# A change to a kernel

A Trainium2 kernel in raw Bass. Each change is traced through the code before it is run; then its result is given, and at the end why.

## The inputs

From the reference program:

~~~python
D_MODEL = 1024
BATCH = 1
SEQ = 1024
DEPTH = 1
D_MIX = D_MODEL
HEAD_DIM = 64
D_HYENA = D_MIX // 2
D_FOURIER = D_MIX - D_HYENA
N_HYENA_HEADS = D_HYENA // HEAD_DIM
N_FOURIER_GROUPS = D_FOURIER // HEAD_DIM
N_MIX_HEADS = N_HYENA_HEADS + N_FOURIER_GROUPS
D_IN_PROJ = 3 * D_HYENA + D_FOURIER
SHORT_CONV = 3
FILTER_EMB = 33
FILTER_BANDS = (FILTER_EMB - 1) // 2
FILTER_ORDER = 64
N_INNER_MLPS = 2
DECAY_FAST_PCT = 0.3
DECAY_SLOW_PCT = 1.5
DECAY_TARGET = 1e-2
N_GROUPS = 4
EXPERTS_PER_GROUP = 8
N_EXPERTS = N_GROUPS * EXPERTS_PER_GROUP
TOP_K = 2
D_EXPERT = D_MODEL // 2
MOE_BLOCK = 128
EPS = 1e-6
CHUNK = 64
BAND_CHUNKS = 9
ATTN_HEADS = 8
ATTN_WIDTH = ATTN_HEADS * HEAD_DIM
POOL_WINDOWS = (2, 4, 8, 16)
POOL_GROUPS = len(POOL_WINDOWS)
POOL_WIDTH = D_MODEL // 2
POOL_GROUP_DIM = POOL_WIDTH // POOL_GROUPS
MAX_REL_DIST = 256
N_REL = 2 * MAX_REL_DIST + 1
D_FF = 2816
CONV_WIDTH = 3
N_BRANCH = 2
_drawn_inputs = setup_inputs
def setup_inputs(seed=0):
    out = dict(first_inputs(seed))
    for name, value in second_inputs(seed + 1).items():
        if name != "x":
            out[name + "_2"] = value
    return out
def setup_inputs(seed=0):
    import zlib
    import numpy as np
    out = dict(_drawn_inputs(seed))
    spreads = {}
    factors = {'f_b_in': 3.695,
     'f_freq': 3.945,
     'b_group': 5.377,
     'b_router': 4.203,
     'b_gate_2': 8.0,
     'rel_bias_2': 6.346,
     'conv_b_2': 6.838}
    for name, (base, spread) in spreads.items():
        noise = np.random.default_rng([zlib.crc32(name.encode()), seed]).standard_normal(out[name].shape)
        drawn = base * np.exp(spread * noise) if base else spread * noise
        out[name] = jnp.asarray(drawn.astype(out[name].dtype))
    for name, factor in factors.items():
        out[name] = (out[name] * factor).astype(out[name].dtype)
    return out
~~~

## The kernel

This version passes the check below. Parts that the changes do not touch are left out, as marked.

~~~python
from contextlib import ExitStack, contextmanager
import numpy as np
import concourse.bass as bass
from concourse import mybir
ALU = mybir.AluOpType
ACT = mybir.ActivationFunctionType
AX_X = mybir.AxisListType.X
F32 = mybir.dt.float32
I32 = mybir.dt.int32
F32R = mybir.dt.float32r
P = 128
SEQ = 1024
# ... lines 13 to 19 left out
HEAD = 64
# ... lines 21 to 56 left out
ATT = HEADS * HEAD
CHUNK = 64
BAND = 9 * CHUNK
KEYS = BAND + CHUNK
# ... lines 61 to 65 left out
FT = D_FF // P
# ... lines 67 to 81 left out
    at, n = COLS[name]
# ... lines 83 to 86 left out
        self.sem = sem
# ... lines 88 to 98 left out
def keep_clock(nc, m, out, n):
    for _ in range(n):
        nc.tensor.matmul(out, m.ident[:], m.ones[:], start=True, stop=True)
# ... lines 102 to 114 left out
    def load(self, engine, s, use, source, first=False):
# ... lines 116 to 118 left out
    def high(self, act, s, use, first=False):
# ... lines 120 to 133 left out
        def sb(part, shape):
            return mem.enter_context(nc.sbuf_tensor(f"{name}_{part}", shape, F32R))
# ... lines 136 to 210 left out
def project_first(nc, m, A, hT, filt):
    with ExitStack() as mem:
        sem = m.sem
        S = 2
# ... lines 215 to 242 left out
        block = mem.enter_context(nc.Block())
# ... lines 244 to 281 left out
        def _(pe):
# ... lines 283 to 322 left out
            for t in range(TT):
# ... lines 324 to 326 left out
                for k in range(KT):
                    last = nc.tensor.transpose(turn_ps[t % 2][:, k, :], scaled[:, t % 2, k * P:(k + 1) * P], m.ident[:])
# ... lines 329 to 331 left out
            for c in range(COUNT):
# ... lines 333 to 342 left out
                if c == SIZE_AFTER:
                    pe.wait_ge(filt.size_step, 2 * 2 * JT + 1)
                    for n in range(HT):
                        last = nc.tensor.matmul(filter_ps[:, 0, n:n + 1], filt.size[:, n * P:(n + 1) * P], m.ones[:, 0:1],
# ... lines 347 to 349 left out
        def _(act):
            def leave(t):
                act.wait_ge(full_done, t + 1)
                nc.scalar.activation(hT[0][:, :, t * P:(t + 1) * P], full[:, t % 2, :, :], ACT.Copy).then_inc(high_done, 1)
            act.wait_ge(m.eps_set, 1)
            for t in range(TT):
# ... lines 356 to 360 left out
                nc.scalar.activation(rms[:, t:t + 1], sums[:, t:t + 1], ACT.Sqrt, bias=m.eps[:], scale=1.0 / D) \
# ... lines 362 to 364 left out
                if t >= 2:
                    leave(t - 2)
            leave(TT - 2)
            ring.high(act, 1, 0, first=True)
            leave(TT - 1)
            for c in range(COUNT):
# ... lines 371 to 373 left out
                if c < 3 * HT:
                    if c >= 2 * HT + 2:
                        act.wait_ge(proj_out, c - 1)
                    nc.scalar.activation(tile_target(c).rearrange("p (h c) -> p h c", h=2), ps[:, c % PAIRS, :, :],
                                         ACT.Identity, bias=col(m.params, "conv_b", c),
                                         scale=col(m.params, "conv_w", 3 * HT + c)).then_inc(centre, 1)
# ... lines 380 to 390 left out
        def _(pool):
            nc.gpsimd.memset(m.ident[:], 0.0).then_inc(m.consts_set, 1)
            nc.gpsimd.memset(m.ones[:], 1.0).then_inc(m.consts_set, 1)
            pool.wait_ge(m.consts_set, 2)
            nc.gpsimd.affine_select(out=m.ident[:], in_=m.ident[:], compare_op=ALU.not_equal, fill=1.0, base=0,
                                    pattern=[[-1, P]], channel_multiplier=1).then_inc(m.consts_set, 1)
            nc.gpsimd.memset(filt.size[:], 0.0).then_inc(filt.size_step, 1)
            for t in range(TT):
                pool.wait_ge(high_done, t + 1)
                here = slice(t * P, (t + 1) * P)
                nc.gpsimd.tensor_tensor(hT[1][:, :, here], full[:, t % 2, :, :], hT[0][:, :, here].bitcast(F32),
                                        ALU.subtract).then_inc(out_done, 1)
            for n in range(2 * JT):
                pool.wait_ge(filt.abs_done, n + 1)
                for way in range(2):
                    pool.wait_ge(filt.size_step, 2 * n + way + 1)
                    nc.gpsimd.tensor_tensor(filt.size[:], filt.size[:], filt.sizes[:, n % 2, way, :], ALU.add) \
                        .then_inc(filt.size_step, 1)
        @block.vector
        def _(dve):
            def turn_out(t):
# ... lines 412 to 415 left out
                scale = m.params[:, at:at + KT].unsqueeze(2).to_broadcast([P, KT, P])
                nc.vector.tensor_tensor(full[:, t % 2, :, :], turn_ps[t % 2], scale, ALU.mult).then_inc(full_done, 1)
# ... lines 418 to 450 left out
            for t in range(TT):
                dve.wait_ge(rms_done, t + 1)
                nc.vector.reciprocal(rstd[:, t:t + 1], rms[:, t:t + 1]).then_inc(rstd_done, 1)
# ... lines 454 to 463 left out
            for c in range(COUNT):
# ... lines 465 to 468 left out
                if c >= 3 * HT:
# ... lines 470 to 473 left out
                    if c == SIZE_AFTER + 1:
                        dve.wait_ge(filt.size_mm, 1)
                        at, n = COLS["f_bias"]
                        nc.vector.reciprocal(m.inv_size[:], filter_ps[:, 0, 0:HT])
# ... lines 478 to 497 left out
def transform_mixes(nc, m, A, filt):
    with ExitStack() as mem:
        def sb(name, shape, dt=F32):
            return mem.enter_context(nc.sbuf_tensor(name, shape, dt))
        sem = m.sem
        SLOTS = 4
# ... lines 504 to 514 left out
        V = flat.rearrange("p (g r f c) -> p g r f c", g=2, r=4, c=BANK)
# ... lines 516 to 546 left out
        block = mem.enter_context(nc.Block())
# ... lines 548 to 564 left out
        def _(sp):
            for n in range(N_TILES):
                if n >= SLOTS:
                    sp.wait_ge(tab_used, n - SLOTS + 1)
                sp.dma_start(place(n), table_tile(n)).then_inc(tab_in[n % SLOTS], 16)
                if n >= BACK + 2:
                    if n == BACK + 2:
                        sp.wait_ge(v_done, 2)
                    load_w_out(sp, n - (BACK + 2))
                if n == 1:
                    sp.dma_start(pair[:], A["pair_table"].rearrange("p t c -> p (t c)")).then_inc(pair_in, 16)
            for k in range(N_TILES - (BACK + 2), KT):
                load_w_out(sp, k)
        @block.tensor
        def _(pe):
# ... lines 580 to 615 left out
            for n in range(2 * JT):
                if n >= 4:
                    pe.wait_ge(z_kept, n - 3)
                for c in range(HT):
                    at = BANK * (n % 2) + residue(n)
                    last = nc.tensor.transpose(ps[:, n % 4, c * P:(c + 1) * P],
                                               m.zT[:, c, at:BANK * (n % 2 + 1):4], m.ident[:])
# ... lines 623 to 669 left out
            for c in range(HT):
                for par in range(2):
                    nc.tensor.matmul(ps[:, 2 * c + par, :].rearrange("p (s i) -> p s i", s=2), m.ident[:], of_parity(m.zT, c, par),
# ... lines 673 to 688 left out
        def _(act):
# ... lines 690 to 704 left out
            for trig, data in enumerate((lag_sum, lag_dif)):
                nc.scalar.activation(lag_neg[:, trig, :, :], data[:, 2 * JT - 2:2 * JT, :], ACT.Copy, scale=-1.0) \
# ... lines 707 to 718 left out
            for i in range(2):
                nc.scalar.activation(mids[:, i, :], ps[:, 4, 0:HT], ACT.Copy, scale=float((1 - 2 * i) / np.sqrt(SEQ * HEAD))).then_inc(mid_kept, 1)
# ... lines 721 to 729 left out
        def _(pool):
            given = m.mixT[:, HT:2 * HT, :]
            pool.wait_ge(U_done, 1)
            nc.gpsimd.tensor_copy(folded[:, 0, :, 0, 0:1], given[:, :, 0:1])
            nc.gpsimd.memset(folded[:, 1, :, 0, 0:1], 0.0)
            for trig, op in enumerate((ALU.add, ALU.subtract)):
                last = nc.gpsimd.tensor_tensor(folded[:, trig, :, 0, 1:QUART], given[:, :, 2:HALF:2],
                                               given[:, :, SEQ - 2:HALF:-2], op)
            last.then_inc(fold_done, 1)
            for trig, op in enumerate((ALU.add, ALU.subtract)):
                last = nc.gpsimd.tensor_tensor(folded[:, trig, :, 1, :], given[:, :, 1:HALF:2],
                                               given[:, :, SEQ - 1:HALF:-2], op)
            last.then_inc(fold_done, 1)
            pool.wait_ge(z_turned, 2 * JT)
            for c in range(HT):
                nc.gpsimd.tensor_scalar(m.zT[:, c, :], m.zT[:, c, :], m.bias_size[:, c:c + 1], None, ALU.mult) \
                    .then_inc(bias_done, 1)
        @block.vector
        def _(dve):
# ... lines 749 to 791 left out
            for f in range(2):
                filtered(f)
                filtered(f + 2)
                spread = V[:, :, :, f, :].rearrange("p g r c -> p (g r) c")
                nc.vector.tensor_tensor(spread[:, 0:7:6, :], U[:, :, 0, f, :], U[:, :, 0, f + 2, :], ALU.add)
                nc.vector.tensor_tensor(spread[:, 2:5:2, :], U[:, :, 0, f, :], U[:, :, 0, f + 2, :], ALU.subtract)
# ... lines 798 to 813 left out
def head_norm_route(nc, m, A):
    with ExitStack() as mem:
        def sb(name, shape, dt=F32):
            return mem.enter_context(nc.sbuf_tensor(name, shape, dt))
        sem = m.sem
        router = m.router
        NH = D // HEAD
        pick = sb("head_pick", [P, KT, NH])
        spread = sb("head_spread", [NH, KT, P])
# ... lines 823 to 851 left out
        spread_done = sem("head_spread_done")
# ... lines 853 to 876 left out
        block = mem.enter_context(nc.Block())
        @block.sync
        def _(sp):
            sp.dma_start(pick[:], A["head_pick"]).then_inc(tables_in, 16)
            sp.dma_start(spread[:], A["head_spread"]).then_inc(tables_in, 16)
            for t in range(TT):
                sp.dma_start(m.res[:, t, :], A["x"][0, t * P:(t + 1) * P, :]).then_inc(m.x_in, 16)
            router.load(sp, A)
            sp.wait_ge(w_rest_done, KT)
            sp.dma_start(g_row, A["norm2_g"].to_broadcast([P, D])).then_inc(g_in, 16)
            for t in range(TT):
                sp.wait_ge(scaled_done, t + 1)
                sp.dma_start(m.hn_dram[t * P:(t + 1) * P, :], scaled[:, t % 2, :]).then_inc(stored[t % 2], 16)
                sp.dma_start(m.mixed_dram[t * P:(t + 1) * P, :], m.res[:, t, :]).then_inc(res_stored, 16)
            for s in range(2):
                sp.wait_ge(stored[s], 16 * TT // 2)
            sp.wait_ge(res_stored, 16 * TT)
        @block.gpsimd
        def _(pool):
            nc.gpsimd.memset(router.w[:], 0.0).then_inc(router.blank, 1)
            for c in range(KT):
                if c >= 2:
                    pool.wait_ge(mean_mm[1], c - 1)
                nc.gpsimd.tensor_tensor(sq[:, 2 + c % 2, :], m.mixT[:, c, BANK:SEQ], m.mixT[:, c, BANK:SEQ], ALU.mult) \
                    .then_inc(squared[1], 1)
        @block.tensor
        def _(pe):
# ... lines 904 to 931 left out
            def turn(t):
# ... lines 933 to 935 left out
                for k in range(KT):
                    last = nc.tensor.transpose(ps_t[:, k // 4, k % 4 * P:(k % 4 + 1) * P], scaled[:, t % 2, k * P:(k + 1) * P],
                                               m.ident[:])
# ... lines 939 to 960 left out
            pe.wait_ge(spread_done, 1)
# ... lines 962 to 979 left out
        def _(act):
# ... lines 981 to 998 left out
            def norm(t):
# ... lines 1000 to 1006 left out
                nc.scalar.activation(rms[:, t:t + 1], sums[:, t:t + 1], ACT.Sqrt, bias=m.eps[:], scale=1.0 / D) \
# ... lines 1008 to 1027 left out
            nc.scalar.activation(spread_r[:], spread[:], ACT.Copy).then_inc(spread_done, 1)
# ... lines 1029 to 1050 left out
        def _(dve):
# ... lines 1052 to 1055 left out
            def head_rstd(h):
                dve.wait_ge(rms_done, h + 1)
                nc.vector.reciprocal(rstd[:], rstd[:]).then_inc(rstd_done, 1)
# ... lines 1059 to 1076 left out
            def norm(t):
                dve.wait_ge(tile_rms, t + 1)
                nc.vector.reciprocal(norm_rstd[:, t:t + 1], rms[:, t:t + 1]).then_inc(tile_rstd, 1)
# ... lines 1080 to 1088 left out
            nc.vector.tensor_tensor(router_pick[:], m.ident[:, 0:NL], m.ident[:, P // 2:P // 2 + NL], ALU.add) \
# ... lines 1090 to 1124 left out
        def sb(name, shape, dt=F32):
            return mem.enter_context(nc.sbuf_tensor(name, shape, dt))
        self.b = sb("router_b", [P, NL])
        self.before = sb("before", [P, P])
# ... lines 1129 to 1196 left out
class Rows:
    SLOTS = 3
# ... lines 1199 to 1206 left out
def route(nc, m, A, router, weights, rows):
    with ExitStack() as mem:
        def sb(name, shape, dt=F32):
            return mem.enter_context(nc.sbuf_tensor(name, shape, dt))
        sem = m.sem
        before, idx, limits, ps = router.before, router.idx, router.limits, router.ps
# ... lines 1213 to 1226 left out
        both = sb("both", [P, TT, EXPERTS])
        earlier = sb("earlier", [P, TT + 1, EXPERTS])
# ... lines 1229 to 1258 left out
        block = mem.enter_context(nc.Block())
        @block.sync
        def _(sp):
            for n in range(RAW_SLOTS):
                weights.load(sp, n)
        @block.tensor
        def _(pe):
            pe.wait_ge(pairs_done, 1)
            nc.tensor.matmul(ps[:, 1, 0:(TT + 1) * EXPERTS], m.ones[:], earlier[:].rearrange("p t e -> p (t e)"),
                             start=True, stop=False)
            last = nc.tensor.matmul(ps[:, 1, 0:TT * EXPERTS], before[:], both[:].rearrange("p t e -> p (t e)"),
                                    start=False, stop=True)
            last.then_inc(rank_mm, 1)
            pe.wait_ge(places_done, 1)
            for slot in range(2):
                for t in range(TT):
                    last = nc.tensor.matmul(ps[0:CAP, 0, 0:BLOCKS], at_row[:, slot, t, :], in_block[:, slot, t, :],
                                            start=(slot == 0 and t == 0), stop=(slot == 1 and t == TT - 1))
            last.then_inc(list_mm, 1)
        @block.gpsimd
        def _(pool):
            nc.gpsimd.memset(rows.data[:], 0.0).then_inc(rows.blank, 1)
            pool.wait_ge(rows.blank, 1)
            pool.wait_ge(ids_done, 1)
            rows.take(pool, 0, m.row_ids[:, 0:1])
            pool.sem_inc(gather_begun, 1)
        @block.scalar
        def _(act):
            act.wait_ge(gdiff_done, 1)
            nc.scalar.activation(gexp[:], gdiff[:], ACT.Exp).then_inc(gexp_done, 1)
            act.wait_ge(diff_done, 1)
            nc.scalar.activation(ratio[:], diff[:], ACT.Exp).then_inc(ratio_done, 1)
            for n in range(SPLIT_SLOTS - 1):
                weights.high(act, n)
        @block.vector
        def _(dve):
# ... lines 1295 to 1315 left out
            step(nc.vector.reciprocal(pg[:], pg[:]))
# ... lines 1317 to 1351 left out
            step(nc.vector.tensor_tensor_scan(incl[:], m.ones[:, 0:EXPERTS], n_over[:], 0.0, ALU.mult, ALU.add))
# ... lines 1353 to 1381 left out
            step(nc.vector.reciprocal(diff[:], diff[:]))
# ... lines 1383 to 1400 left out
def experts(nc, m, A, weights, taken):
    with ExitStack() as mem:
        def sb(name, shape, dt=F32):
            return mem.enter_context(nc.sbuf_tensor(name, shape, dt))
        sem = m.sem
        S = 2
        R = taken.SLOTS
# ... lines 1408 to 1438 left out
        block = mem.enter_context(nc.Block())
        def turn_rows(pe, s):
            for k in range(KT):
                last = nc.tensor.transpose(ps_x[:, k, 0:CAP], rows[:, s, k * P:(k + 1) * P], m.ident[0:CAP, 0:CAP])
            last.then_inc(x_turned, 1)
        def turn_hidden(pe):
            for f in range(FE):
                last = nc.tensor.transpose(ps_hid[:, f, 0:CAP], hid[:, f * P:(f + 1) * P], m.ident[0:CAP, 0:CAP])
# ... lines 1447 to 1516 left out
        def _(pool):
            def gather(b):
                pool.wait_ge(x_turned, b - R + 1)
                taken.take(pool, b % R, m.row_ids[:, b:b + 1])
# ... lines 1521 to 1524 left out
            for b in range(1, R):
                taken.take(pool, b, m.row_ids[:, b:b + 1])
            count = over_count(pool)
            for b in range(EXPERTS):
                if b + R < EXPERTS:
                    gather(b + R)
# ... lines 1531 to 1545 left out
        def _(pe):
            def turn(b):
                pe.wait_ge(rows_in[b % R], 16 * (b // R + 1))
                if b:
                    pe.wait_ge(x_rest_done, b)
                turn_rows(pe, b % R)
# ... lines 1552 to 1589 left out
            def over(j):
                pe.wait_ge(rows_in[0], (j + (len(range(0, EXPERTS, R)) + 1)) * 16)
# ... lines 1592 to 1733 left out
def project_second(nc, m, A, hT):
    with ExitStack() as mem:
        sem = m.sem
        S = 4
# ... lines 1738 to 1747 left out
        squares, final_row, gamma_row, gamma_cols = (m.attT[:, i, :] for i in range(4))
# ... lines 1749 to 1775 left out
        pooled = m.attT
# ... lines 1777 to 1783 left out
        block = mem.enter_context(nc.Block())
# ... lines 1785 to 1839 left out
        def _(pe):
# ... lines 1841 to 1855 left out
            for k in range(KT):
                last = nc.tensor.transpose(ps[:, 0, k // 4, k % 4 * P:(k % 4 + 1) * P], gamma_cols[:, k * P:(k + 1) * P], m.ident[:])
            last.then_inc(row_turned, 1)
            for t in range(TT):
# ... lines 1860 to 1862 left out
                for k in range(KT):
                    last = nc.tensor.transpose(turn_ps(t)[:, k // 4, k % 4, :], scaled[:, t % 2, k * P:(k + 1) * P], m.ident[:])
# ... lines 1865 to 1914 left out
        def _(act):
            def square(n, t):
# ... lines 1917 to 1919 left out
                nc.scalar.activation(rms[n][:, t:t + 1], totals[n][:, t:t + 1], ACT.Sqrt, bias=m.eps[:], scale=1.0 / D) \
# ... lines 1921 to 1939 left out
            for j, (kind, c) in enumerate(jobs):
# ... lines 1941 to 1954 left out
                if j < EARLY:
                    for half in range(2):
                        last = nc.scalar.activation(out[:, half * BANK:(half + 1) * BANK], bank(j, half), ACT.Copy,
                                                    scale=HEAD ** -0.5 if kind == "q" else 1.0)
                    last.then_inc(job_out, 1)
                elif out is not None:
                    nc.scalar.activation(out.rearrange("p (h c) -> p h c", h=2), ps[:, j % 4, :, :], ACT.Copy,
                                         scale=HEAD ** -0.5 if kind == "q" else 1.0).then_inc(job_out, 1)
# ... lines 1963 to 1990 left out
        def _(dve):
# ... lines 1992 to 1998 left out
                                                   op0=ALU.mult, op1=ALU.add).then_inc((half_summed, summed)[slot], 1)
            def inverse(n, t):
                dve.wait_ge(rms_done[n], t + 1)
                nc.vector.reciprocal(rstd[n][:, t:t + 1], rms[n][:, t:t + 1]).then_inc(rstd_done[n], 1)
                dve.wait_ge(rstd_done[n], t + 1)
            def final_norm(t):
                if t == 0:
                    dve.wait_ge(final_in, 16)
                inverse(0, t)
                nc.vector.scalar_tensor_tensor(out=m.res[:, t, :], in0=m.res[:, t, :], scalar=rstd[0][:, t:t + 1],
                                               in1=final_row, op0=ALU.mult, op1=ALU.mult).then_inc(normed, 1)
            def next_norm(t):
                if t == 0:
                    dve.wait_ge(row_done, 1)
                inverse(1, t)
                if t >= 2:
                    dve.wait_ge(turned, t - 1)
                nc.vector.scalar_tensor_tensor(out=scaled[:, t % 2, :], in0=m.res[:, t, :], scalar=rstd[1][:, t:t + 1],
                                               in1=gamma_row, op0=ALU.mult, op1=ALU.mult).then_inc(scaled_done, 1)
            def leave(t):
                dve.wait_ge(high_done, t + 1)
                nc.vector.tensor_tensor(tile_of(hT[1], t), turn_ps(t), tile_of(hT[0], t).bitcast(F32), ALU.subtract) \
                    .then_inc(out_done, 1)
            at, _ = COLS["norm_mix_pre_2"]
            nc.vector.tensor_copy(gamma_cols.rearrange("p (k c) -> p k c", k=KT),
                                  m.params[:, at:at + KT].unsqueeze(2).to_broadcast([P, KT, P])).then_inc(cols_done, 1)
            for t in range(TT + 2):
                if 1 <= t <= TT:
                    final_norm(t - 1)
                if t == 1:
                    ring.rest(dve, 0, 0)
                if t < TT:
                    put_together(t)
                if 1 <= t <= TT:
                    next_norm(t - 1)
                if t >= 2:
                    leave(t - 2)
                if 2 <= t <= EARLY:
                    ring.rest(dve, t - 1, 0)
            dve.wait_ge(others_kept, 16 * (TT - 2))
            for a in (u, sums):
                last = nc.vector.memset(a[:, :, 0:PAD], 0.0)
            last.then_inc(padded, 1)
            split, pooled_next = S, 0
            for j, (kind, c) in enumerate(jobs):
                if kind != "g":
                    if split < NW:
                        ring.rest(dve, split % S, split // S)
                        split += 1
                    if pooled_next < HT and J["u", pooled_next] < j:
                        g = pooled_next
                        dve.wait_ge(window, WINDOW_STEPS[g])
                        nc.vector.scalar_tensor_tensor(out=pooled[:, g, :], in0=sums[:, g % 2, PAD:],
                                                       scalar=1.0 / WINDOWS[g], in1=u[:, g % 2, PAD:], op0=ALU.mult,
                                                       op1=ALU.subtract).then_inc(pooled_done, 1)
                        pooled_next += 1
                else:
                    job_done(dve, j)
                    dve.wait_ge(job_out, j)
                    nc.vector.tensor_scalar(m.poolT[:, c, :].rearrange("p (h c) -> p h c", h=2), ps[:, j % 4, :, :],
                                            col(m.params, "pool_scale_2", c), None, ALU.mult).then_inc(job_out, 1)
            while split < NW:
                ring.rest(dve, split % S, split // S)
                split += 1
            n = NW - 1
            dve.wait_ge(ring.used[n % S], n // S + 1)
            for t in range(1, TT, 2):
                nc.vector.tensor_copy(m.v[:, t, :], ps[:, t // 2, t % 2, :])
WINDOW_STEPS = [sum(i + 2 for i in range(g + 1)) for g in range(HT)]
def band_attention(nc, m, A):
    with ExitStack() as mem:
        def sb(name, shape, dt=F32):
            return mem.enter_context(nc.sbuf_tensor(name, shape, dt))
        sem = m.sem
        R = 3
        ITEMS = [(i, c) for i in reversed(range(TT)) for c in range(HT)]
        N = len(ITEMS)
        score = sb("score", [P, R, 2, KEYS])
        top = sb("top_score", [P, N, 2])
        ntop = sb("neg_top", [P, N, 2])
# ... lines 2079 to 2086 stand in the diff
        score_mm = sem("score_mm")
        score_out = sem("score_out")
        ntop_done = sem("ntop_done")
        exp_done = sem("exp_done")
# ... lines 2091 to 2098 stand in the diff
        def key_tiles(i):
            return min(i + 1, KEY_TILES)
        @block.sync
        def _(sp):
            for s in range(2):
                at = (4 * ATT // P + s * KT) * P
                sp.dma_start(m.gates_raw[s], A["w_in_2"][0].rearrange("(k p) n -> p k n", p=P)[:, :, at:at + P]) \
                    .then_inc(m.gates_in[s], 16)
        PER_BANK = BANK // P
        def copies(n):
            return -(-2 * key_tiles(ITEMS[n][0]) // PER_BANK)
        def copies_before(n):
            return sum(copies(i) for i in range(n))
        @block.tensor
        def _(pe):
            def scores(n):
                i, c = ITEMS[n]
                width = key_tiles(i) * P
                first_key = (i + 1) * P - width
                if n:
                    pe.wait_ge(score_out, 2 * n)
                for at in range(0, width, BANK):
                    n_keys = min(BANK, width - at)
                    for h in range(2):
                        rows = slice(HEAD * h, HEAD * (h + 1))
                        last = nc.tensor.matmul(ps_s[:, h, at:at + n_keys], m.qT[rows, c, i * P:(i + 1) * P],
                                                m.kT[rows, c, first_key + at:first_key + at + n_keys],
                                                start=True, stop=True)
                last.then_inc(score_mm, 1)
            def turn(n):
                nk = key_tiles(ITEMS[n][0])
# ... lines 2130 to 2136 stand in the diff
                    if at % PER_BANK == PER_BANK - 1 or at == 2 * nk - 1:
                        last.then_inc(turned, 1)
            def values(n):
# ... lines 2140 to 2156 stand in the diff
                if 1 <= n <= N:
                    turn(n - 1)
                if n >= 2:
                    values(n - 2)
        @block.scalar
        def _(act):
            def exponent(n, h):
                width = key_tiles(ITEMS[n][0]) * P
                act.wait_ge(ntop_done, 2 * n + h + 1)
                nc.scalar.activation(score[:, n % R, h, 0:width], score[:, n % R, h, 0:width], ACT.Exp,
                                     bias=ntop[:, n, h:h + 1], accum_out=total[:, n, h:h + 1]).then_inc(exp_done, 1)
            def leave(n, b):
                tiles = slice(b * PER_BANK, min((b + 1) * PER_BANK, 2 * key_tiles(ITEMS[n][0])))
                act.wait_ge(turned, copies_before(n) + b + 1)
                if n >= 2:
                    act.wait_ge(pv_mm, n - 1)
                nc.scalar.activation(probT[:, n % 2, tiles, :].rearrange("p j q -> p (j q)"),
                                     ps_p[:, tiles.start * P:tiles.stop * P], ACT.Copy).then_inc(probT_done, 1)
            for n in range(N + 1):
                for h in range(2):
                    if n:
                        for b in range(copies(n - 1)):
                            if min(b, 1) == h:
# ... lines 2180 to 2196 stand in the diff
                    i, c = ITEMS[n]
                    width = key_tiles(i) * P
                    dve.wait_ge(score_mm, n + 1)
                    for h in range(2):
                        if n >= R:
                            dve.wait_ge(turned, copies_before(n - R + 1))
                        scored(nc, score[:, n % R, h, 0:width], ps_s[:, h, 0:width], m.bias[:, 2 * c + h, KEYS - width:KEYS],
                               top[:, n, h:h + 1]).then_inc(score_out, 1)
# ... lines 2205 to 2220 stand in the diff
    with ExitStack() as mem:
        def sb(name, shape, dt=F32):
            return mem.enter_context(nc.sbuf_tensor(name, shape, dt))
        sem = m.sem
        S = 2
        place = [m.res[:, i, :] for i in range(TT)]
        ring = SplitRing(nc, m, mem, "gates_w", S, [KT, P], m.gates_raw, raw_in=m.gates_in)
        att_high = sb("attT_high", [P, HT, SEQ], F32R)
        w_at = nc.sbuf_base + -nc.sbuf_base % 32
        w_raw = sb("branches_w", [P, S, HT, P])
        w_high = sb("branch_w_high", [P, S, HT, P], F32R)
        pool_high = nc.alloc_sbuf_tensor_at("poolT_high", [P, HT, SEQ], F32R, offset=m.res_at + HT * SEQ * 4)
        w_rest = nc.alloc_sbuf_tensor_at("branches_w_rest", [P, S, HT, P], F32R, offset=w_at)
        att_rest = nc.alloc_sbuf_tensor_at("attT_rest", [P, HT, SEQ], F32R, offset=m.branches_at)
        pool_rest = nc.alloc_sbuf_tensor_at("poolT_rest", [P, HT, SEQ], F32R, offset=m.branches_at + HT * SEQ * 4)
        data = (m.attT, m.poolT)
        data_high, data_rest = (att_high, pool_high), (att_rest, pool_rest)
        gate = [place[2 + s] for s in range(S)]
        ps_g = mem.enter_context(nc.psum_tensor("gates_ps", [P, S, 2, BANK], F32))
        ps_y = mem.enter_context(nc.psum_tensor("branches_ps", [P, S, 2, BANK], F32))
        w_in = [sem(f"branch_w_in{s}") for s in range(S)]
        w_high_done = [sem(f"branch_w_high_done{s}") for s in range(S)]
        w_rest_done = [sem(f"branch_w_rest_done{s}") for s in range(S)]
        data_high_done = sem("branch_data_high_done")
        data_rest_done = sem("branch_data_rest_done")
        gate_out = [sem(f"gate_out{s}") for s in range(S)]
        branch_mm = [sem(f"branch_mm{s}") for s in range(S)]
        branch_out = [sem(f"branch_out{s}") for s in range(S)]
        gated = sem("second_branch_gated")
        block = mem.enter_context(nc.Block())
        first_gate = 4 * ATT // P
        w2 = A["w_in_2"][0].rearrange("(k p) n -> p k n", p=P)
        outs = [A[n][0].rearrange("(k p) n -> p k n", p=P) for n in ("w_attn_out_2", "w_pool_out_2")]
        @block.sync
        def _(sp):
            def gate_load(s, d):
                ring.load(sp, s, d, w2[:, :, bass.ds((d + (first_gate + s * KT)) * P, P)])
            def branch_load(s, d, first=False):
                if not first:
                    sp.wait_ge(branch_mm[s], d)
                sp.dma_start(w_raw[:, s, :, :], outs[s][:, :, bass.ds(d * P, P)]).then_inc(w_in[s], 16)
            for s in range(S):
                branch_load(s, 0, first=True)
            with sp.Fori(1, KT) as d:
                for s in range(S):
                    gate_load(s, d)
                for s in range(S):
                    branch_load(s, d)
            for k in range(2):
                sp.wait_ge(ring.rest_done[k], KT)
                sp.dma_start(m.w_o_raw[k], A["w_o_2"][0, k * P:(k + 1) * P, :]).then_inc(m.w_o_in[k], 16)
        @block.tensor
        def _(pe):
            def feature_tile(d, first=False):
                for s in range(S):
                    ring.arrived(pe, s, d)
                    if not first:
                        pe.wait_ge(gate_out[s], d)
                    for half in range(2):
                        cols = slice(half * BANK, (half + 1) * BANK)
                        for k in range(KT):
                            last = product(nc, ps_g[:, s, half, :], ring.parts(s, k), (hT[0][:, k, cols], hT[1][:, k, cols]),
                                           start=(k == 0), stop=(k == KT - 1))
                    last.then_inc(ring.used[s], 1)
                for s in range(S):
                    pe.wait_ge(w_rest_done[s], d + 1)
                    if first:
                        pe.wait_ge(data_rest_done, HT * (s + 1))
                    else:
                        pe.wait_ge(branch_out[s], d)
                    for half in range(2):
                        cols = slice(half * BANK, (half + 1) * BANK)
                        for k in range(HT):
                            last = product(nc, ps_y[:, s, half, :], (w_high[:, s, k, :], w_rest[:, s, k, :]),
                                           (data_high[s][:, k, cols], data_rest[s][:, k, cols]),
                                           start=(k == 0), stop=(k == HT - 1))
                    last.then_inc(branch_mm[s], 1)
            feature_tile(0, first=True)
            with pe.Fori(1, KT) as d:
                feature_tile(d)
# ... lines 2301 to 2366 left out
class PostNorm:
    def __init__(self, nc, m, mem, name, res):
        def sb(part, shape):
            return mem.enter_context(nc.sbuf_tensor(f"{name}_{part}", shape, F32))
# ... lines 2371 to 2384 left out
    def scalar_part(self, nc, act, m, t, ps):
# ... lines 2386 to 2390 left out
        nc.scalar.activation(self.rms[:, t:t + 1], self.sums[:, t:t + 1], ACT.Sqrt, bias=m.eps[:], scale=1.0 / D) \
            .then_inc(self.rms_done, 1)
    def vector_part(self, nc, dve, m, t, ps, res_in=None):
# ... lines 2394 to 2400 left out
        nc.vector.reciprocal(self.rstd[:, t:t + 1], self.rms[:, t:t + 1]).then_inc(self.rstd_done, 1)
# ... lines 2402 to 2409 left out
def mix_output(nc, m, A, raw, blocks, up):
    with ExitStack() as mem:
        sem = m.sem
# ... lines 2413 to 2427 left out
        block = mem.enter_context(nc.Block())
        @block.sync
        def _(sp):
            wide.load(sp)
            sp.dma_start(norm.gamma[:], A["norm_mix_post_2"].to_broadcast([P, D])).then_inc(norm.gamma_in, 16)
            for t in range(TT):
                sp.wait_ge(wide.w_rest, t + 1)
                sp.dma_start(m.res[:, t, :], m.res_dram[t * P:(t + 1) * P, :]).then_inc(res_tile_in[t], 16)
            for t in range(TT):
                sp.wait_ge(norm.added, t + 1)
                sp.dma_start(m.res_dram[t * P:(t + 1) * P, :], m.res[:, t, :]).then_inc(kept[t // (TT // 2)], 16)
                if t == TT // 2:
                    sp.wait_ge(kept[0], 16 * TT // 2)
                    sp.wait_ge(scaled_done, TT // 2)
                    for f in range(2):
                        up.load(sp, f)
            sp.wait_ge(kept[1], 16 * TT // 2)
        @block.tensor
        def _(pe):
            def turn(t):
                pe.wait_ge(scaled_done, t + 1)
                if t >= 2:
                    pe.wait_ge(hT_done, t - 1)
                for k in range(KT):
                    last = nc.tensor.transpose(ps_t[:, t % 2, k, :], scaled[:, t % 2, k * P:(k + 1) * P], m.ident[:])
                last.then_inc(turned, 1)
            for t in range(TT):
                wide.tile_product(pe, t, norm.left_psum, t - 1, between=None if t == 0 else lambda: turn(t - 1))
            turn(TT - 1)
        @block.scalar
        def _(act):
            def second_norm(t):
# ... lines 2460 to 2464 left out
                nc.scalar.activation(rms[:, t:t + 1], sums[:, t:t + 1], ACT.Sqrt, bias=m.eps[:], scale=1.0 / D) \
# ... lines 2466 to 2479 left out
        def _(dve):
# ... lines 2481 to 2483 left out
            def normed(t):
                dve.wait_ge(rms_done, t + 1)
                nc.vector.reciprocal(rstd[:, t:t + 1], rms[:, t:t + 1]).then_inc(rstd_done, 1)
# ... lines 2487 to 2565 left out
def ffn_up(nc, m, A, blocks, up, pieces):
    with ExitStack() as mem:
        def sb(name, shape, dt=F32):
            return mem.enter_context(nc.sbuf_tensor(name, shape, dt))
        sem = m.sem
        H = KT // 2
        SLOTS = 10
# ... lines 2573 to 2599 left out
        block = mem.enter_context(nc.Block())
# ... lines 2601 to 2620 left out
        def _(sp):
            def load(f):
                sp.wait_ge(rest_done, AT[f - 2, "P4"] + 1)
                sp.wait_ge(sums_done, 4 * (f - 1))
                up.load(sp, f)
            for f in range(FT):
                if f + 2 < FT:
                    load(f + 2)
                if f:
                    sp.wait_ge(prod, f)
                    sp.dma_start(m.prod_dram[f - 1], value[:, (f - 1) % 2, :]).then_inc(stored[(f - 1) % 2], 16)
                if f == FT - 1:
                    sp.wait_ge(rest_done, len(PLAN))
                    sp.wait_ge(sums_done, 4 * FT)
                    for i in range(2):
                        sp.wait_ge(stored[i], 16 * (FT // 2 - 1))
                    for n in range(pieces.SLOTS):
                        pieces.load(sp, n)
            for i in range(2):
                sp.wait_ge(stored[i], 16 * (FT // 2 - i))
# ... lines 2641 to 2660 left out
        def _(pe):
            for n, (f, name) in enumerate(PLAN):
                pe.wait_ge(rest_done, n + 1)
                if n >= 8:
                    f_then, name_then = PLAN[n - 8]
                    if name_then == "P1":
                        pe.wait_ge(first_kept, f_then + 1)
                    else:
                        joined_to(pe, f_then, READ_BY[name_then])
                s, given = n % SLOTS, GIVEN[name]
                if f == 0:
                    pe.wait_ge(blocks.rest_done, given + 1)
                for k in range(H):
                    last = product(nc, bank(f, name), (op_high[:, s, k, :], op_rest[:, s, k, :]),
                                   blocks.parts(given, k),
                                   start=(k == 0), stop=(k == H - 1))
                last.then_inc(used, 1)
        @block.scalar
        def _(act):
# ... lines 2680 to 2690 left out
            def centre(f, s, into, given, centred):
                nc.scalar.activation(into, given, ACT.Identity,
                                     bias=m.params[:, bias_at + s * FT + f:bias_at + s * FT + f + 1],
                                     scale=m.params[:, taps_at + (4 + s) * FT + f:taps_at + (4 + s) * FT + f + 1]) \
# ... lines 2695 to 2777 left out
class DownPieces:
    SLOTS = 3
# ... lines 2780 to 2789 left out
def ffn_down(nc, m, A, pieces):
    with ExitStack() as mem:
        sem = m.sem
        S = pieces.SLOTS
        QUAD = 4
        N = 2 * FT
# ... lines 2796 to 2814 left out
        block = mem.enter_context(nc.Block())
        @block.sync
        def _(sp):
            for n in range(S, N):
                sp.wait_ge(x_rest_done, n - S + 1)
                sp.wait_ge(ring.rest_done[n % S], n // S)
                if n == FT - 1:
                    sp.wait_ge(last_stored, 16)
                pieces.load(sp, n)
                if n == 2 * S:
                    sp.wait_ge(last_prod, 1)
                    sp.dma_start(m.prod_dram[FT - 1], value).then_inc(last_stored, 16)
                if n == S:
                    sp.dma_start(norm.gamma[:], A["norm_ffn_post_2"].to_broadcast([P, D])).then_inc(norm.gamma_in, 16)
                    sp.dma_start(res[:], m.res_dram.rearrange("(t p) d -> p t d", p=P)).then_inc(norm.res_in, 16)
            for t in range(TT):
                sp.wait_ge(norm.added, t + 1)
                sp.dma_start(A["out"][0, t * P:(t + 1) * P, :], res[:, t, :]).then_inc(stored, 16)
            sp.wait_ge(stored, 16 * TT)
# ... lines 2834 to 2869 left out
        def _(act):
            def leave(t):
                tile_done(act, t)
                norm.scalar_part(nc, act, m, t, ps[:, t % QUAD, :, :])
            for n in range(N):
                if n == S:
                    f = FT - 1
                    nc.scalar.activation(value, value_raw, ACT.Identity, bias=m.params[:, bias_at + f:bias_at + f + 1],
                                         scale=m.params[:, taps_at + 4 * FT + f:taps_at + 4 * FT + f + 1]).then_inc(last_centre, 1)
                    nc.scalar.activation(gate[:], gate[:], ACT.Gelu_apprx_tanh).then_inc(last_gelu, 1)
                if n == FT:
                    for t in range(QUAD - 1):
                        leave(t)
# ... lines 2883 to 2887 left out
                if n == FT + 1:
                    leave(QUAD - 1)
            for t in range(QUAD, TT):
                leave(t)
        @block.vector
        def _(dve):
            for n in range(N):
# ... lines 2895 to 2918 left out
def second_block(nc, m, A, section):
# ... lines 2920 to 2922 left out
    with ExitStack() as mem:
        mem.enter_context(nc.sbuf_tensor("mixT2_room", [P, KT, SEQ], F32))
        m.mixT = m.mixT2
        with ExitStack() as mem2:
            def sb(name, shape, dt=F32):
                return mem2.enter_context(nc.sbuf_tensor(name, shape, dt))
            m.branches_at = nc.sbuf_base + -nc.sbuf_base % 32
            m.attT = sb("attT", [P, HT, SEQ])
# ... lines 2931 to 2968 left out
class Shared:
    def __init__(self, nc, ctx):
        def sb(name, shape, dt=F32):
            return ctx.enter_context(nc.sbuf_tensor(name, shape, dt))
        self.sem = nc.alloc_semaphore
        self.params = sb("params", [P, N_COLS])
        self.ident = sb("ident", [P, P])
        self.ones = sb("ones", [P, P])
# ... lines 2977 to 2994 left out
        def sem(name):
            made.append(nc.alloc_semaphore(name))
            return made[-1]
        self.sem = sem
        yield
        self.sem = whole
        nc.clear_and_free_semaphores(made)
        nc.all_engine_barrier()
def _tables():
# ... lines 3004 to 3010 left out
    scale = 1.0 / np.sqrt(SEQ * HEAD)
    dft = np.stack([np.cos(whole[:HALF]), -np.sin(whole[:HALF]), np.cos(whole[HALF:]), -np.sin(whole[HALF:])]) * scale
    d = np.arange(HEAD, dtype=np.float64)
    small = 2 * np.pi / HEAD * np.outer(d, d)
    pair = np.zeros((P, 2, P))
    for i in range(P // HEAD):
        s = slice(i * HEAD, (i + 1) * HEAD)
        pair[s, 0, s] = np.cos(small)
        pair[s, 1, s] = np.sin(small)
    in_head = (np.arange(D)[:, None] // HEAD == np.arange(D // HEAD)).reshape(KT, P, D // HEAD)
# ... lines 3021 to 3029 left out
    before = np.triu(np.ones((P, P)), 1)
    out = dict(half_tables=trig, back_tables=back, dft_tables=dft, pair_table=pair, head_pick=in_head.transpose(1, 0, 2) / HEAD,
# ... lines 3032 to 3073 left out
~~~

## The check

Each version is built for the chip and then run in the instruction-level simulator with its race detector on. The run must end, and the outputs must be finite and agree with the reference within bounds. A version can fail by a data race, a semaphore race, a deadlock, NaN or inf, wrong values, a read of memory that it has not written, or a refusal by the build. The simulator fills memory that was never written with NaN and refuses most reads of bytes that still belong to an earlier tile. The race detector takes semaphore waits and drains, with what follows from them, as order. Queue order serves between TensorE's matmuls and transposes, except in the row-tile case below; on another engine it does not order a compute instruction's write after an earlier compute instruction's read, whatever the distance. It also counts as data races, when nothing orders them, two engines on one PSUM bank and 32-partition quadrant, reads included; two matmuls from different row tiles of one tiling mode into one bank and quadrant; and two Pool instructions in which different Q7 cores both read or both write the same 16 partitions, the cores being counted from each operand's start partition. A wait on an engine's compute instruction covers its earlier compute instructions. Most reads of SBUF or PSUM bytes last written under another tensor's name are refused, padding included.

## Change 1, to the kernel above

~~~diff
--- before.py
+++ after.py
@@ -2079,8 +2079,6 @@
         total = sb("total", [P, N, 2])
         inv = sb("inv_total", [P, N, 2])
         probT = sb("probT", [P, 2, 2 * KEY_TILES, P])
-        spread = sb("inv_spread", [P, 2, 2, HEAD])
-        scale = sb("inv_across", [P, 2, P])
         ps_s = mem.enter_context(nc.psum_tensor("score_ps", [P, 2, 2 * BANK], F32))
         ps_p = mem.enter_context(nc.psum_tensor("prob_ps", [P, 3 * BANK], F32))
         ps_o = mem.enter_context(nc.psum_tensor("att_ps", [P, BANK], F32))
@@ -2091,8 +2089,7 @@
         turned = sem("prob_turned")
         probT_done = sem("probT_done")
         inv_done = sem("inv_done")
-        spread_done = sem("spread_done")
-        scale_done = sem("inv_across_done")
+        prob_done = sem("prob_scaled")
         pv_mm = sem("pv_mm")
         attT_done = sem("attT_done")
         block = mem.enter_context(nc.Block())
@@ -2130,7 +2127,7 @@
                 for at in range(2 * nk):
                     h, j = at // nk, at % nk
                     if j == 0:
-                        pe.wait_ge(exp_done, 2 * n + h + 1)
+                        pe.wait_ge(prob_done, 2 * n + h + 1)
                     if at % PER_BANK == 0 and n:
                         pe.wait_ge(probT_done, copies_before(n - 1) + min(at // PER_BANK + 1, copies(n - 1)))
                     last = nc.tensor.transpose(ps_p[:, at * P:(at + 1) * P], score[:, n % R, h, j * P:(j + 1) * P], m.ident[:])
@@ -2140,17 +2137,16 @@
                 i, c = ITEMS[n]
                 nk = key_tiles(i)
                 pe.wait_ge(probT_done, copies_before(n + 1))
-                if n:
-                    pe.wait_ge(attT_done, n)
+                if n >= 2:
+                    pe.wait_ge(attT_done, n - 1)
+                at = n % 2 * P
                 for j in range(nk):
                     for h in range(2):
                         head = (2 * c + h) * HEAD
-                        nc.tensor.matmul(ps_o[HEAD * h:HEAD * (h + 1), 0:P],
-                                         m.v[:, i + 1 - nk + j, head:head + HEAD], probT[:, n % 2, h * nk + j, :],
-                                         start=(j == 0), stop=(j == nk - 1))
-                pe.wait_ge(spread_done, n + 1)
-                nc.tensor.matmul(ps_o[:, P:2 * P], spread[:, n % 2, :, :].rearrange("p h d -> p (h d)"), m.ident[:],
-                                 start=True, stop=True).then_inc(pv_mm, 1)
+                        last = nc.tensor.matmul(ps_o[HEAD * h:HEAD * (h + 1), at:at + P],
+                                                m.v[:, i + 1 - nk + j, head:head + HEAD], probT[:, n % 2, h * nk + j, :],
+                                                start=(j == 0), stop=(j == nk - 1))
+                last.then_inc(pv_mm, 1)
             for n in range(N + 2):
                 if n < N:
                     scores(n)
@@ -2180,17 +2176,20 @@
                                 leave(n - 1, b)
                     if n < N:
                         exponent(n, h)
-        @block.gpsimd
-        def _(pool):
-            for n in range(N):
-                pool.wait_ge(inv_done, n + 1)
-                if n >= 2:
-                    pool.wait_ge(pv_mm, n - 1)
-                for h in range(2):
-                    last = nc.gpsimd.tensor_scalar(spread[:, n % 2, h, :], m.ones[:, 0:HEAD], inv[:, n, h:h + 1], None, ALU.mult)
-                last.then_inc(spread_done, 1)
         @block.vector
         def _(dve):
+            def scale_probs(n):
+                width = key_tiles(ITEMS[n][0]) * P
+                for h in range(2):
+                    dve.wait_ge(exp_done, 2 * n + h + 1)
+                    nc.vector.reciprocal(inv[:, n, h:h + 1], total[:, n, h:h + 1]).then_inc(inv_done, 1)
+                    dve.wait_ge(inv_done, 2 * n + h + 1)
+                    nc.vector.tensor_scalar(score[:, n % R, h, 0:width], score[:, n % R, h, 0:width], inv[:, n, h:h + 1],
+                                            None, ALU.mult).then_inc(prob_done, 1)
+            def leave(n):
+                i, c = ITEMS[n]
+                dve.wait_ge(pv_mm, n + 1)
+                nc.vector.tensor_copy(m.attT[:, c, i * P:(i + 1) * P], ps_o[:, n % 2 * P:(n % 2 + 1) * P]).then_inc(attT_done, 1)
             dve.wait_ge(m.masked, 2)
             for n in range(N + 2):
                 if n < N:
@@ -2205,16 +2204,11 @@
                         dve.wait_ge(score_out, 2 * n + h + 1)
                         nc.vector.tensor_scalar(ntop[:, n, h:h + 1], top[:, n, h:h + 1], -1.0, None, ALU.mult) \
                             .then_inc(ntop_done, 1)
-                if 1 <= n <= N:
-                    dve.wait_ge(exp_done, 2 * n)
-                    nc.vector.reciprocal(inv[:, n - 1, :], total[:, n - 1, :]).then_inc(inv_done, 1)
-                if n >= 2:
-                    i, c = ITEMS[n - 2]
-                    dve.wait_ge(pv_mm, n - 1)
-                    nc.vector.tensor_copy(scale[:, n % 2, :], ps_o[:, P:2 * P]).then_inc(scale_done, 1)
-                    dve.wait_ge(scale_done, n - 1)
-                    nc.vector.tensor_tensor(m.attT[:, c, i * P:(i + 1) * P], ps_o[:, 0:P], scale[:, n % 2, :],
-                                            ALU.mult).then_inc(attT_done, 1)
+                if n >= 3:
+                    leave(n - 3)
+                if n < N:
+                    scale_probs(n)
+            leave(N - 1)
 def scored(nc, out, raw, bias, top):
     return nc.vector.tensor_tensor_reduce(out, raw, bias, 1.0, LOWEST, ALU.add, ALU.max, top)
 def gated_mix(nc, m, A, hT):
~~~

### Trace

1. Hunks in order.
 - Allocation: `spread` and `scale` go from SBUF. The PSUM tensors stay: `ps_s` [P, 2, 2*BANK], `ps_p` [P, 3*BANK], `ps_o` [P, BANK].
 - Semaphores: `spread_done` and `scale_done` go, `prob_done` comes.
 - `turn`: the wait moves from `exp_done` to `prob_done`, with the same count 2n+h+1.
 - `values`: the wait changes from `attT_done >= n` to `attT_done >= n - 1` for n >= 2. The output goes to columns `at = n % 2 * P` of `ps_o`. The spread matmul is removed and `pv_mm` sits on the last product.
 - Pool block: removed.
 - Vector: `scale_probs` and `leave` are added. The old reciprocal, copy and multiply tail is replaced by `leave(n - 3)`, `scale_probs(n)` and a final `leave(N - 1)`.

2. Removed names. Does anything still wait on `spread_done` or `scale_done`, or read `spread` or `scale`? Their uses printed in the diff are all minus lines: the PE wait, the Pool increments, the DVE copy. The Pool block's waits on `inv_done` and `pv_mm` go with it. The only `inv_done` wait now is `dve.wait_ge(inv_done, 2 * n + h + 1)`, and the new reciprocals increment it twice per item, so 2n+h+1 matches. Nothing is orphaned.

3. The chain through `score`. For n=0, h=0, DVE writes `score[:,0,0]` with `scored`, and ACT waits on `ntop_done >= 1`, which follows a wait on `score_out`. ACT exponentiates in place and writes `total`, raising `exp_done` to 1. DVE waits on `exp_done >= 1`, takes the reciprocal into `inv[:,0,0:1]`, waits on `inv_done >= 1`, scales in place and raises `prob_done` to 1. The reciprocal-to-scalar dependence has its semaphore, as the Trainium skill's VectorE page requires for a same-engine read after write. PE `turn(0)` waits on `prob_done` 1 and then 2. For a middle trip, n=10 uses slot 1 and counts 21 and 22, which also agree.
 Could `scored(n)` at n=3 overwrite slot 0 too early? It waits on `turned >= copies_before(1)`, meaning every transpose of item 0 has completed, and those follow `scale_probs(0)`. Slot reuse is therefore ordered.

4. Operand legality. `tensor_scalar` takes an F32 SBUF tensor and a [P, 1] F32 SBUF scalar, with output to SBUF. `tensor_copy` reads PSUM into F32 SBUF. Both are ordinary VectorE forms. Each `total` and `inv` column is written before it is read. SBUF use shrinks.

5. Is there a cycle of waits? Take DVE trip n.
 - `scored(n)` needs PE `scores(n)`, which follows `values(n-3)` from PE trip n-1. That needs `probT_done` through item n-3, copied by ACT in its trip n-2, and `attT_done >= n-4`, which is `leave(n-5)` from DVE trip n-2. Both lie earlier.
 - `leave(n-3)` needs `pv_mm >= n-2`, which is the same `values(n-3)`.
 - `scale_probs(n)` needs `exponent(n, h)`. ACT first does `leave(n-1, 0)`, needing `turn(n-1)` on PE trip n, which needs `prob_done >= 2n`, raised by `scale_probs(n-1)` in the previous DVE trip.
 - That ACT leave also needs `pv_mm >= n-2`, already met.

 The tail: with eight token tiles and four head pairs, N is 32. The DVE loop runs n=0..33, leaving items 0..30, and `leave(31)` follows. PE's last trip runs `values(31)` after waiting on `attT_done >= 30`, which `leave(29)` supplies at DVE trip 32. No cycle appears.

6. `ps_o`, the accumulator. The columns alternate: item 0 in 0:128, item 1 in 128:256, item 2 in 0:128. `values(2)` waits on `attT_done >= 1`, which is `leave(0)`, so the columns themselves are never overwritten early. Within an item, h=0 writes partitions 0-63 and h=1 writes 64-127, which are different quadrants, so each head's `start` clears only its own quadrants' bits. The accumulated values survive.

7. Does the column split also separate the engines? `ps_o` is [P, BANK] F32, 512 fp32 per partition, which is 2 KiB: one bank. Both halves, 0:128 and 128:256, are in it. The Trainium skill's PSUM page says a collision is judged by bank and 32-partition quadrant, disjoint columns included. The question is then whether PE `values(n)` is ordered against DVE `leave(n-1)`.
 Take n=1 against `leave(0)`. `values(1)` waits on `probT_done >= copies_before(2)`; since n < 2 there is no `attT_done` wait. `leave(0)` waits on `pv_mm >= 1`, which is only `values(0)`.

8. Can another path order that pair? PE trip 3 is `scores(3)`, `turn(2)`, `values(1)`.
 - `scores(3)` waits on `score_out >= 6`, from DVE trip 2.
 - `turn(2)` waits on `prob_done` up to 6, which is `scale_probs(2)`, the end of DVE trip 2, and on `probT_done` for item 1, which ACT raises after `turn(1)`.
 - `values(1)` adds only that `probT_done`.

 DVE `leave(0)` is in trip 3, after `scored(3)` and the `ntop` work, hence later than everything PE waited for. In the other direction, `scored(3)` waits on `score_mm >= 4`, given by `scores(3)` before `values(1)` is issued, and `leave(0)` waits on `values(0)` alone. Neither direction has an edge. PE is free to write columns 128:256 on all four quadrants while DVE reads columns 0:128 on all four.

9. A middle pair, n=16. `values(16)` waits on `attT_done >= 15`, which is `leave(14)`. `leave(15)` is in DVE trip 18, and PE reaches `values(16)` in its trip 18 with waits reaching only `scale_probs(17)`. It is equally unordered. At the end, `values(31)` waits on `attT_done >= 30` (`leave(29)`), while `leave(30)` in DVE trip 33 waits on `pv_mm >= 31`, which is `values(30)`. That is unordered again. The old `attT_done >= n` wait was what kept PE off the bank until the previous item had been read out.

10. The other PSUM tensors. `ps_s` takes four banks and `ps_p` three, all whole banks, so `ps_o` is the eighth. `scores(n)` waits for both `score_out` counts of item n-1, and `turn` waits per bank on `probT_done`. The new DVE work touches neither tensor, so no second conflict appears there.

11. Weighing. Scaling before the value product gives the same mathematics, the counts are consistent, and no cycle or illegal operand shows. The one fault is the missing order between PE writes of one half of `ps_o` and DVE reads of the other half in the same bank and quadrants. It arises for every consecutive item pair, first between `values(1)` and `leave(0)`. The forecast is a data race by PSUM bank conflict.

Verdict before the run: it fails with a data race (chance of passing: 4 in 100).

### Result

The version failed with a data race.

~~~text
PsumBankConflict: PSUM bank conflict (core 0): DVE READ(att_ps) and the earlier PE WRITE(att_ps) both use PSUM bank 7, partitions 0-31, and nothing orders them: the earlier instruction is PE instruction #5393 and engine DVE is only synchronized with PE instructions through #5374.
Prior Instruction I-10910 :  PE Matmult out=[dt.float32@att_ps_set+128:[[512, 64], [1, 128]]] in=[dt.float32@probT_set+1792:[[2560, 128], [1, 128]], dt.float32@v_set+3712:[[4096, 128], [1, 64]]] start_tensor_calc=False stop_tensor_calc=True tile_size=(128, 64) tile_position=(0, 0) 
Current Instruction I-12029 : DVE TensorCopy wait:S[pv_mm]>=1 out=[dt.float32@attT_set+896:[[4096, 128], [1, 128]]] in=[dt.float32@att_ps_set:[[512, 128], [1, 128]]]  update:S[attT_done]++1
~~~

## Trying a fix

Step 7 found it: the PE write at `att_ps_set+128` (#5393) is the last head-0 product of `values(1)`, and the DVE read waiting on `pv_mm` >= 1 is `leave(0)`, covered only through #5374. With all eight banks taken, `values(n)` must wait for `leave(n-1)`.

~~~diff
--- before.py
+++ after.py
@@ -2138,6 +2138,6 @@
                 nk = key_tiles(i)
                 pe.wait_ge(probT_done, copies_before(n + 1))
-                if n >= 2:
-                    pe.wait_ge(attT_done, n - 1)
+                if n:
+                    pe.wait_ge(attT_done, n)
                 at = n % 2 * P
                 for j in range(nk):
~~~

Every product of item n now follows `leave(n-1)`, and `leave(n)` already waits for that item's products, so `ps_o` has one user at a time. The risk is a cycle: in trip n+2, `leave(n-1)` needs only `scores(n+2)`, earlier transposes and `values(n-1)`, all issued on PE before `values(n)`. The last wait, 31, is met by `leave(30)`. A fault hidden behind the first remains possible but none shows in the counts. Chance of passing: 93 in 100.

The patched version passed the check.

The run confirms that the restored `attT_done` wait orders each readout before the next item's products and deadlocks nothing; the patched version was not run on a chip. It cures the fault. The alternating columns stay, but the overlap they allowed is given up. The forecast's "needs only" is too narrow: in DVE order `leave(n-1)` also follows `scale_probs(n+1)`, hence ACT's exponents, which `turn(n+1)` already waited for.

## Why change 1 failed

The deciding rule is the check's and the Trainium skill's PSUM page: two engines on one bank and 32-partition quadrant conflict, disjoint columns included. Before the change, `pe.wait_ge(attT_done, n)` put every readout ahead of the next item's products.

A chip has this hazard too: the same page measures such overlaps as `PSUM_COLLISION`, status 1004, with readers mostly getting wrong data. This kernel was not run there.

The trace in hindsight. The forecast was right, and by the right cause. Steps 7 and 8 decided it and hold; the message names exactly their pair. Step 10's "the eighth" agrees with the printed bank 7.

Recounted: `prob_done` 21 and 22 at n=10, slot 1; `leave(29)` in DVE trip 32 for `attT_done >= 30`; and `turn(2)` reaching only `scale_probs(2)`.

Steps 3 and 5, on the new scaling chain and the absence of a deadlock, are supported by the patched version, which keeps `scale_probs` and the place of `leave(n - 3)`. Its `attT_done` wait is tighter than the one step 5 weighed: PE trip n now needs `leave(n-3)` from DVE trip n, and the run still ended.

The later pairs of step 9 did not appear in the message, since the run stopped at the first conflict. The values of `BANK`, `HT` and `TT` used in steps 5 and 7 stand on left-out lines; the message's row strides of 512 and 4096 and its offset 896 (7*128) bear out 512, 4 and 8.

To carry over. When a change double-buffers a PSUM accumulator by columns and loosens the wait that guarded its readout, check whether both halves lie in one 2 KiB bank; if they do, the write to one half and the read of the other still need an order, in one direction or the other, for the same quadrants.
